# A change to a kernel

A Trainium2 kernel in raw Bass. Each change is traced through the code before it is run; then its result is given, and at the end why.

## The inputs

From the reference program:

~~~python
D_MODEL = 1024
BATCH = 1
SEQ = 256
DEPTH = 1
RET_HEADS = 4
RET_V_DIM = D_MODEL // 2 // RET_HEADS
RET_QK_DIM = RET_V_DIM // 2
RET_CHUNK = 128
ATT_HEAD_DIM = 64
ATT_HEADS = D_MODEL // 2 // ATT_HEAD_DIM
DILATED_CONFIGS = ((128, 1), (512, 4), (2048, 16))
N_EXPERTS = 16
EC_CAPACITY_FACTOR = 2
D_FF_EXPERT = 2048
RET_QK_W = RET_HEADS * RET_QK_DIM
RET_V_W = RET_HEADS * RET_V_DIM
ATT_W = ATT_HEADS * ATT_HEAD_DIM
MIX_WIDTH = RET_V_W + ATT_W
IN_PROJ_WIDTH = 2 * RET_QK_W + 2 * RET_V_W + 3 * ATT_W
RMS_EPS = 1e-6
GN_EPS = 1e-5
MASK_VALUE = -1e30
DEPTH_2 = 2
POOL_GROUPS = 4
POOL_GROUP_DIM = 128
POOL_WIDTH = POOL_GROUPS * POOL_GROUP_DIM
POOL_WINDOWS = (2, 4, 8, 16)
LRU_HEADS = 10
LRU_HEAD_DIM = 128
LRU_WIDTH = LRU_HEADS * LRU_HEAD_DIM
CONV_WIDTH = 4
LRU_C = 8.0
D_FF = 2816
EPS = 1e-6
IN_WIDTH = POOL_WIDTH + 2 * LRU_WIDTH + 2 * D_MODEL
_drawn_inputs = setup_inputs
def setup_inputs(seed=0):
    out = dict(first_inputs(seed))
    for name, value in second_inputs(seed + 1).items():
        if name != "x":
            out[name + "_2"] = value
    return out
def setup_inputs(seed=0):
    import zlib
    import numpy as np
    out = dict(_drawn_inputs(seed))
    spreads = {}
    factors = {'g_pre_mix': 3.035,
     'g_post_ffn': 8.0,
     'norm_ffn1_2': 5.054,
     'norm_mix_2': 3.944,
     'pool_b_2': 51.052,
     'conv_b_2': 3.479,
     'lru_b_a_2': 49.927,
     'lru_b_x_2': 38.147,
     'norm_ffn2_2': 5.966,
     'final_norm_2': 8.734}
    for name, (base, spread) in spreads.items():
        noise = np.random.default_rng([zlib.crc32(name.encode()), seed]).standard_normal(out[name].shape)
        drawn = base * np.exp(spread * noise) if base else spread * noise
        out[name] = __import__('jax').numpy.asarray(drawn.astype(out[name].dtype))
    for name, factor in factors.items():
        out[name] = (out[name] * factor).astype(out[name].dtype)
    return out
~~~

## The kernel

This version passes the check below. Parts that the changes do not touch are left out, as marked.

~~~python
from contextlib import ExitStack
import numpy as np
import concourse.bass as bass
from concourse import mybir
F32 = mybir.dt.float32
F32R = mybir.dt.float32r
BF16 = mybir.dt.bfloat16
I32 = mybir.dt.int32
U32 = mybir.dt.uint32
ALU = mybir.AluOpType
ACT = mybir.ActivationFunctionType
AX = mybir.AxisListType
P = 128
D = 1024
S = 256
KD = D // P
# ... lines 17 to 71 left out
    def before(self, name, turn=0):
# ... lines 73 to 136 left out
class Groups:
    def __init__(self, groups):
        self.n = {name: i for i, (name, _, _) in enumerate(groups)}
        self.engine = [e for _, e, _ in groups]
# ... lines 141 to 161 left out
    def bank_free(self, name, layer):
        waits = {}
        for b in self.banks(self.n[name]):
# ... lines 165 to 170 left out
            waits[e] = max(waits.get(e, 0), value)
        return list(waits.items())
class Splits:
# ... lines 174 to 183 left out
    def ready(self, name, unit, layer):
# ... lines 185 to 209 left out
def block_kernel(nc, a, out):
# ... lines 211 to 219 left out
    with ctx:
# ... lines 221 to 226 left out
        with nc.sbuf_tensor("ring", [P, SLOTS - OUTER_SLOTS, SLOT], F32) as ring, \
                nc.sbuf_tensor("work", [P, KD * S + WORK_AND_H_HI], F32) as work:
# ... lines 229 to 327 left out
        squares = [work[:, at:at + KD * S].rearrange("p (c t) -> p c t", c=KD) for at in (ffn_end, 0)]
# ... lines 329 to 363 left out
        psum = ctx.enter_context(nc.psum_tensor("psum", [P, 8 * 512], F32))
        bank = [psum[:, 512 * b:512 * (b + 1)] for b in range(8)]
# ... lines 366 to 395 left out
        rows_done, head_hi, head_lo = sem("rows_done"), sem("head_hi"), sem("head_lo")
# ... lines 397 to 418 left out
        x_moe_ready, y_high_ready, sq_added = sem("x_moe_ready"), sem("y_high_ready"), sem("sq_added")
# ... lines 420 to 426 left out
        l_sq, l_sum, l_ms, l_std = sem("l_sq"), sem("l_sum"), sem("l_ms"), sem("l_std")
# ... lines 428 to 441 left out
        dve_first, dve_layer = sem("dve_first"), sem("dve_layer")
# ... lines 443 to 486 left out
        def _(sp):
            def load(name, dst, src, turn=None):
# ... lines 489 to 492 left out
                else:
                    sp.wait_ge(tile_done[s], ring_plan.before(name, turn))
                    sp.sem_inc(slot_granted, 1)
# ... lines 496 to 550 left out
            def expert_weights(e, tiles, turn, last=False):
# ... lines 552 to 554 left out
                for name, _, _ in tiles:
# ... lines 556 to 563 left out
                    elif kind == "down" and last and q in low_columns_loaded:
                        s = ring_plan.slot(name)
                        sp.wait_ge(tile_done[s], ring_plan.before(name, turn))
                        sp.sem_inc(slot_granted, 1)
# ... lines 568 to 590 left out
            with sp.Fori(0, LAYERS) as l:
# ... lines 592 to 599 left out
                for name, _, _, _ in layer_tiles():
# ... lines 601 to 605 left out
                    sp.sem_inc(slot_granted, 1)
# ... lines 607 to 649 left out
        def _(pool):
# ... lines 651 to 665 left out
            step(pool.tensor_tensor(mixed_gain, mixed_gain, gain_rows[:, 0, :], ALU.add))
# ... lines 667 to 669 left out
            with pool.Fori(0, LAYERS) as l:
# ... lines 671 to 674 left out
                step(pool.tensor_tensor(pool_a[:, :, 1:T], pool_u[:, :, 1:T], pool_u[:, :, 0:T - 1], ALU.add))
                step(pool.tensor_tensor(pool_b[:, 1:4, 3:T], pool_a[:, 1:4, 3:T], pool_a[:, 1:4, 1:T - 2], ALU.add))
                step(pool.tensor_tensor(pool_a[:, 2:4, 7:T], pool_b[:, 2:4, 7:T], pool_b[:, 2:4, 3:T - 4], ALU.add))
                step(pool.tensor_tensor(pool_b[:, 3:4, 15:T], pool_a[:, 3:4, 15:T], pool_a[:, 3:4, 7:T - 8], ALU.add))
                pool.sem_inc(pool_sums, 1)
                assert step.n == step.per
        @block.tensor
        def _(pe):
            pe.sem_inc(group_done, groups.total)
# ... lines 684 to 796 left out
            def win_unit(n):
# ... lines 798 to 803 left out
                if i in (1, 5):
                    pe.wait_ge(first_lo_ready, first_splits.ready(name, 1, 0))
# ... lines 806 to 813 left out
                else:
                    pe.wait_ge(first_lo_ready, first_splits.ready(name, half, 0))
# ... lines 816 to 922 left out
            for s in (6, 7):
                pe.sem_inc(tile_done[s], 1)
# ... lines 925 to 929 left out
            def wout_products(t, i, ks, opens=False, closes=False):
                name = ("wout", i)
                pe.wait_ge(first_lo_ready, first_splits.ready(name, 1, 0))
# ... lines 933 to 956 left out
            pe.sem_inc(tile_done[8], 1)
# ... lines 958 to 963 left out
            for s in (ring_plan.slot(("wout", 1)), 4, 5):
                pe.sem_inc(tile_done[s], 1)
# ... lines 966 to 1000 left out
            pe.sem_inc(tile_done[SPARE], 1)
# ... lines 1002 to 1129 left out
                                   start=(j == 0 and c % 2 == 0), stop=True, skip_group_check=True)
                    if c % 2:
                        mm.then_inc(moe_done, 1)
            for e in range(AHEAD):
                expert(e, e, 0)
            with pe.Fori(0, TURNS - 1) as turn:
                for j in range(TOGETHER):
                    expert(turn * TOGETHER + (j + AHEAD), j + AHEAD, turn)
            for j in range(TOGETHER):
                expert((TURNS - 1) * TOGETHER + (j + AHEAD), j + AHEAD, TURNS - 1, j == TOGETHER - 1)
            def keep_warm(dst, w, n):
                for _ in range(n):
                    pe.matmul(dst[:, 0:S], w[:, 0, 0:P], w[:, 0, 0:S], start=True, stop=True)
            def mean_square(n, buffer):
                pe.wait_ge(l_sum, n)
                pe.matmul(bank[6][:, 0:S], mean_d[:].broadcast_to([P, P]), squares[buffer][:, 0, :],
                          start=True, stop=True).then_inc(l_ms, 1)
            pe.wait_ge(head_lo, KD + 1)
            keep_warm(bank[2], hi_unit(("upa", 0, 0), 0), 34)
            for l in range(LAYERS):
                def tile(name, k, n):
                    pe.wait_ge(loaded[ring_plan.slot(name)], ring_plan.loaded(name, l))
                    return slot_view(name, k, n)
                def open_group(name):
                    for e, n in groups.bank_free(name, l):
                        pe.wait_ge(emptied[e], n)
                    return bank[groups.bank(name)]
                def h_both(k):
                    low = h_lo_[:, S * k:S * (k + 1)]
                    return bass.AP(low.tensor, low.offset, [low.ap[0], (KD * S + WORK, 2), (1, S)])
                def paired_passes(group, tile_name, unit):
                    open_group(group)
                    pe.wait_ge(lo_ready, splits.ready(tile_name, unit, l))
                    w_hi, w_lo = hi_unit(tile_name, unit), lo_unit(tile_name, unit)
                    for b in range(2):
                        dst, cols = bank[groups.bank(group) + b], slice(P * b, P * (b + 1))
                        for k in range(KD):
                            pe.matmul(dst, w_hi[:, k, cols], h_both(k), start=(k == 0), stop=False)
                    for b in range(2):
                        dst, cols = bank[groups.bank(group) + b], slice(P * b, P * (b + 1))
                        for k in range(KD):
                            mm = pe.matmul(dst[:, 0:S], w_lo[:, k, cols], h_hi_[:, S * k:S * (k + 1)], start=False,
                                           stop=(k == KD - 1))
                    mm.then_inc(group_done, 1)
                def wait_emptied(name):
                    e, n = groups.emptied(name, l)
                    pe.wait_ge(emptied[e], n)
                def three_passes(group, tile_name, unit, hi, lo, blocks, before_k=None, first=0):
                    dst = open_group(group)
                    pe.wait_ge(lo_ready, splits.ready(tile_name, unit, l))
                    n_k = parts_of(tile_name)[0]
                    w_hi, w_lo = hi_unit(tile_name, unit), lo_unit(tile_name, unit)
                    for b in range(blocks):
                        out_b, cols = dst[:, S * b:S * (b + 1)], slice(P * (first + b), P * (first + b + 1))
                        for k in range(n_k):
                            if before_k and b == 0:
                                before_k(k)
                            tokens = slice(S * k, S * (k + 1))
                            pe.matmul(out_b, w_hi[:, k, cols], hi[:, tokens], start=(k == 0), stop=False)
                            pe.matmul(out_b, w_hi[:, k, cols], lo[:, tokens], start=False, stop=False)
                            mm = pe.matmul(out_b, w_lo[:, k, cols], hi[:, tokens], start=False, stop=(k == n_k - 1))
                    mm.then_inc(group_done, 1)
                def project(group, tile_name, unit):
                    three_passes(group, tile_name, unit, h_hi_, h_lo_, 2)
                def first_projections(names, tile_name, i):
                    dst = [open_group(name) for name in names]
                    pe.wait_ge(lo_ready, splits.ready(tile_name, 1, l))
                    for b in range(2):
                        if b:
                            mean_square(3 * l + (i + 1), i == 2)
                        cols = slice(P * b, P * (b + 1))
                        order = [(k, q) for k in range(KD) for q in range(2)]
                        for k, q in order if b == 0 else sorted(order, key=lambda kq: kq[1]):
                            if b == 0 and q == 0:
                                pe.wait_ge(h_lo_ready, l * 24 + (8 * i + k + 1))
                            w_hi, w_lo = hi_unit(tile_name, q), lo_unit(tile_name, q)
                            out_b, tokens = dst[q][:, S * b:S * (b + 1)], slice(S * k, S * (k + 1))
                            pe.matmul(out_b, w_hi[:, k, cols], h_hi_[:, tokens], start=(k == 0), stop=False)
                            pe.matmul(out_b, w_hi[:, k, cols], h_lo_[:, tokens], start=False, stop=False)
                            mm = pe.matmul(out_b, w_lo[:, k, cols], h_hi_[:, tokens], start=False, stop=(k == KD - 1))
# ... lines 1210 to 1219 stand in the diff
                    names, tile_name = (("a", f, 0), ("a", f, 1)), ("upa", f, 0)
                    for name in names:
# ... lines 1222 to 1233 stand in the diff
                                    dst, cols = bank[groups.bank(names[q]) + b], slice(P * b, P * (b + 1))
                                    pe.matmul(dst, w_hi[:, k, cols], h_both(k), start=(k == 0), stop=False)
                                    mm = pe.matmul(dst[:, 0:S], w_lo[:, k, cols], h_hi_[:, S * k:S * (k + 1)],
                                                   start=False, stop=(k == KD - 1))
                                if k == KD - 1:
                                    mm.then_inc(group_done, 1)
                                    if q == 0:
                                        square_of_chunk(7, 8).then_inc(l_ms, 1)
                        return
                    pe.wait_ge(lo_ready, splits.ready(tile_name, 1, l))
                    first, second = slice(0, P), slice(P, 2 * P)
                    split_at = KD - 2 if i == 2 else KD - 1
                    for ks in (range(split_at), range(split_at, KD)):
                        for k in ks:
                            pe.wait_ge(h_lo_ready, l * 24 + (8 * i + k + 1))
                            for q in range(2):
                                pe.matmul(bank[groups.bank(names[q])], hi_unit(tile_name, q)[:, k, first], h_both(k),
                                          start=(k == 0), stop=False)
                        for q in range(2):
                            for k in ks:
                                pe.matmul(bank[groups.bank(names[q])][:, 0:S], lo_unit(tile_name, q)[:, k, first],
                                          h_hi_[:, S * k:S * (k + 1)], start=False, stop=(k == KD - 1))
                    mean_square(3 * l + (i + 1), i == 2)
                    for q in range(2):
                        dst = bank[groups.bank(names[q]) + 1]
                        for k in range(KD):
                            pe.matmul(dst, hi_unit(tile_name, q)[:, k, second], h_both(k), start=(k == 0), stop=False)
                        for k in range(KD):
                            mm = pe.matmul(dst[:, 0:S], lo_unit(tile_name, q)[:, k, second], h_hi_[:, S * k:S * (k + 1)],
                                           start=False, stop=(k == KD - 1))
                        mm.then_inc(group_done, 1)
                def ffn(f, i):
                    first_pairs(f, i)
                    for j in range(5):
                        for kind, part in (("upa", "a"), ("upb", "b")):
                            for q in range(2):
                                if j or kind == "upb":
                                    paired_passes((part, f, 2 * j + q), (kind, f, j), q)
                    paired_passes(("a", f, 10), ("upab", f), 0)
                    paired_passes(("b", f, 10), ("upab", f), 1)
                    def u_chunk(k):
                        if k % 2 == 0:
                            pe.wait_ge(u_lo_ready, l * 22 + (11 * f + k // 2 + 1))
                    def u_both(k):
                        low = u_lo[:, S * k:S * (k + 1)]
                        return bass.AP(low.tensor, low.offset, [low.ap[0], (FK * S + 4 * 512, 2), (1, S)])
                    for c in range(KD):
                        name = ("dn", f, c)
                        dst = open_group(name)
                        pe.wait_ge(lo_ready, splits.ready(name, 0, l))
                        w_hi, w_lo = hi_unit(name, 0), lo_unit(name, 0)
                        run = 2 if c == 0 else FK
                        for first in range(0, FK, run):
                            ks = range(first, first + run)
                            for k in ks:
                                if c == 0:
                                    u_chunk(k)
                                pe.matmul(dst, w_hi[:, k, :], u_both(k), start=(k == 0), stop=False)
                            for k in ks:
                                mm = pe.matmul(dst[:, 0:S], w_lo[:, k, :], u_hi[:, S * k:S * (k + 1)], start=False,
                                               stop=(k == FK - 1))
                        mm.then_inc(group_done, 1)
                ffn(0, 0)
                for i in (1, 2):
                    for q in range(2):
                        if i == 1:
                            if q == 0:
                                first_projections((("lru", 0), ("lru", 1)), ("proj", 1), 1)
                        else:
                            project(("lru", 2 * (i - 1) + q), ("proj", i), q)
                project(("lru", 4), ("proj", 3), 0)
                project(("gelu", 0), ("proj", 3), 1)
                def per_head(name, w, first, src, heads):
                    dst = open_group(name)
                    for b, hd in enumerate(heads):
                        mm = pe.matmul(dst[:, S * b:S * (b + 1)], w[:, first + hd, :], src[:, hd, :],
                                       start=True, stop=True)
                    mm.then_inc(group_done, 1)
                def recurrence_gates(q):
                    pe.wait_ge(v_ready, l * 5 + (q + 1))
# ... lines 1314 to 1358 left out
            pe.wait_ge(l_sum, 3 * LAYERS + 1)
            for t in range(TT):
                mm = pe.matmul(bank[6][:, t:t + 1], squares[0][:, 0, P * t:P * (t + 1)], mean_d[:], start=True, stop=True)
            mm.then_inc(l_ms, 1)
        @block.scalar
        def _(act):
# ... lines 1365 to 1388 left out
            def head_high(k):
# ... lines 1390 to 1395 left out
                act.copy(ring_r[:, SPLIT_SLOTS + first_splits.hi_slot(name), part],
                         ring[:, ring_plan.slot(name), part]).then_inc(head_hi, 1)
# ... lines 1398 to 1405 left out
            act.sem_inc(first_hi_ready, 2)
# ... lines 1407 to 1562 left out
            act.sem_inc(y_ready, 1)
            act.sem_inc(y_high_ready, 1)
            act.sem_inc(gT_ready, 1)
# ... lines 1566 to 1611 left out
            for part in (slice(2048, 3072), slice(3072, 4096)):
                act.copy(ring_r[:, s, part], ring[:, ring_plan.slot(name), part]).then_inc(head_hi, 1)
            def next_input(k, gain, buffer):
                act.activation(h_hi[:, k, :], x[:, k, :], ACT.Identity, scale=gain).then_inc(h_hi_ready, 1)
                act.activation(squares[buffer][:, k, :], x[:, k, :], ACT.Square).then_inc(l_sq, 1)
            def layer_root(n, buffer):
                act.wait_ge(l_ms, n)
                act.activation(squares[buffer][:, 1, :], bank[6][:, 0:S], ACT.Sqrt, bias=EPS).then_inc(l_std, 1)
            for k in range(KD):
                act.wait_ge(x_moe_ready, k + 1)
# ... lines 1622 to 1624 left out
            act.sem_inc(emptied["act"], groups.per["act"])
# ... lines 1626 to 1776 left out
        def _(dve):
# ... lines 1778 to 1780 left out
            step(dve.tensor_reduce(first_rows[:], ident[:, 0::32], AX.X, ALU.add))
# ... lines 1782 to 1794 left out
            for dilation in (4, 16):
                step(dve.tensor_scalar(keep.bitcast(I32), relint, dilation - 1, None, ALU.bitwise_and))
                step(dve.scalar_tensor_tensor(out=mult_, in0=keep.bitcast(I32), scalar=0.0, in1=mult_,
                                              op0=ALU.is_equal, op1=ALU.add))
            step(dve.tensor_scalar(negdist_, mult_, 0.0, NEG, ALU.is_equal, ALU.mult))
            step(dve.tensor_tensor(negdist_, negdist_, dist, ALU.subtract))
            def modulation(i):
# ... lines 1802 to 1806 left out
                if i >= 2:
                    dve.wait_ge(modT_done, {3: 2, 4: 4, 6: 6, 8: 7, 9: 7, 10: 8, 11: 8}.get(i, i - 1))
# ... lines 1809 to 1814 left out
            def modulation_columns(i):
# ... lines 1816 to 1820 left out
                elif i in (7, 9):
                    dve.wait_ge(router_loaded, 48)
                    s = KD * (i // 2 - 3)
                    dve.tensor_tensor(mod[:, 24 + s:24 + s + KD], half[:, 0:KD], bias_wide[:, s:s + KD],
                                      ALU.add).then_inc(mod_ready, 1)
                else:
                    at = fo["b_ada"] + 4 * i
                    out_cols = mod[:, 4 * i:4 * i + 4]
                    step(dve.tensor_reduce(out_cols, half.rearrange("p (c n) -> p c n", n=P)[:, :, 0::32], AX.X, ALU.add))
                    dve.tensor_tensor(out_cols, out_cols, first_cols[:, at:at + 4], ALU.add).then_inc(mod_ready, 1)
            def split_first(name, units=(0, 1)):
                for unit in units:
                    dve.wait_ge(first_hi_ready, first_splits.ready(name, unit, 0))
# ... lines 1834 to 1845 left out
            dve.scalar_tensor_tensor(out=gains[:, 0, :], in0=mod[:, 8:16], scalar=1.0,
                                     in1=first_cols[:, fo["g_pre_mix"]:fo["g_pre_mix"] + KD], op0=ALU.add,
# ... lines 1848 to 1850 left out
            def head_low(k):
                name = ("win", 3)
                dve.wait_ge(head_hi, k + 1)
# ... lines 1854 to 1856 left out
            for k in range(KD):
                step(dve.tensor_scalar(h[:, k, :], mixin[:, k, :], gains[:, 0, k:k + 1], mod[:, k:k + 1], ALU.mult, ALU.add))
# ... lines 1859 to 1861 left out
            dve.sem_inc(first_lo_ready, 2)
# ... lines 1863 to 1877 left out
            def layer_constants():
                dve.wait_ge(softexp_ready, 2)
                step(dve.tensor_scalar(soft[:, 2, :], soft[:, 1, :], 2.0, None, ALU.add))
# ... lines 1881 to 1884 left out
                for n in (17, 15, 13, 11, 9, 7, 5, 3):
                    step(dve.scalar_tensor_tensor(out=soft[:, 4, :], in0=soft[:, 4, :], scalar=1.0 / n, in1=soft[:, 3, :],
                                                  op0=ALU.add, op1=ALU.mult))
                step(dve.scalar_tensor_tensor(out=soft[:, 4, :], in0=soft[:, 4, :], scalar=1.0, in1=soft[:, 2, :],
                                              op0=ALU.add, op1=ALU.mult))
                step(dve.tensor_scalar(soft[:, 5, :], decay_in[:], -1.0, 0.0, ALU.mult, ALU.max))
                step(dve.scalar_tensor_tensor(out=soft[:, 5, :], in0=soft[:, 4, :], scalar=2.0, in1=soft[:, 5, :],
                                              op0=ALU.mult, op1=ALU.add))
# ... lines 1893 to 1914 left out
            def att_scores(hd):
                dve.wait_ge(att_scored, hd // 2 + 1)
                sc = s_att[:, hd % 2].rearrange("p t s -> p (t s)")
                step(dve.scalar_tensor_tensor(out=sc, in0=negdist_, scalar=2.0 ** -(hd + 1), in1=bank[4 + hd % 2],
                                              op0=ALU.mult, op1=ALU.add))
                dve.tensor_reduce(att_max[:, hd % 2, :], s_att[:, hd % 2], AX.X, ALU.max,
                                  negate=True).then_inc(att_max_ready, 1)
            def att_sums(hd):
# ... lines 1923 to 1925 left out
                for t in range(TT):
                    ins = dve.tensor_tensor_reduce(p_att[:, hd % 2, t, :], s_att[:, hd % 2, t, :], mult_[:, S * t:S * (t + 1)],
                                                   1.0, 0.0, ALU.mult, ALU.add, att_sum[:, hd % 2, t:t + 1])
                step(ins)
                dve.reciprocal(att_inv[:, hd % 2, :], att_sum[:, hd % 2, :]).then_inc(att_inv_ready, 1)
            def values_centred(t):
# ... lines 1932 to 1936 left out
                step(dve.tensor_reduce(rv_sum, heads, AX.X, ALU.add))
                dve.scalar_tensor_tensor(out=rv[:, t, :].rearrange("p (h v) -> p h v", h=RET_HEADS),
                                         in0=rv_sum.unsqueeze(2).broadcast_to([P, RET_HEADS, P]), scalar=-1.0 / P, in1=heads,
                                         op0=ALU.mult, op1=ALU.add).then_inc(rv_ready, 1)
# ... lines 1941 to 1946 left out
            def router_weights():
                dve.wait_ge(mod_ready, 8)
                step(dve.scalar_tensor_tensor(out=gain2, in0=mod[:, 32:40], scalar=1.0, in1=gain_wide, op0=ALU.add,
# ... lines 1950 to 1954 left out
                for n in (4, 2, 1):
                    ins = dve.tensor_tensor(router_shift[:, 0:n, :], router_shift[:, 0:n, :], router_shift[:, n:2 * n, :],
                                            ALU.add)
# ... lines 1958 to 2036 left out
            def gain(i, at, name, plus):
                return dve.scalar_tensor_tensor(out=gains[:, i, :], in0=mod[:, at:at + KD], scalar=plus,
                                                in1=first_cols[:, fo[name]:fo[name] + KD], op0=ALU.add, op1=ALU.mult)
# ... lines 2040 to 2051 left out
            def mean_and_eps(t):
                dve.wait_ge(squares_done, TT + (3 if t else 1))
                dve.tensor_scalar(ms_col[:, 3 * t:3 * t + 1], ms_col[:, 3 * t:3 * t + 1], EPS, None,
                                  ALU.add).then_inc(mixed_taken, 1)
            def add_mixed(t):
                rstd = inverse(2 * t)
                dve.wait_ge(mixed_taken, 3 * t + 3)
                for half in range(2):
                    def columns_of(row):
                        return row.rearrange("p (q k) -> p q k", k=KD)[:, :, 4 * half:4 * half + 4]
                    dve.scalar_tensor_tensor(out=columns_of(x_t[:, t, :]), in0=columns_of(gated), scalar=rstd,
                                             in1=columns_of(x_t[:, t, :]), op0=ALU.mult, op1=ALU.add).then_inc(x_added, 1)
            def token_logits(t):
                dve.wait_ge(logits_done, t + 1)
                step(dve.scalar_tensor_tensor(out=logits[:, t, :], in0=bank[7 - 2 * t][:, 0:E], scalar=inv_col[:, 2 * t + 1:2 * t + 2],
                                              in1=shift_row, op0=ALU.mult, op1=ALU.add))
# ... lines 2068 to 2104 left out
            step(dve.tensor_copy(topf, topi))
            def spread_of(first, n):
                dve.tensor_tensor(spread[:, first:first + n, :],
                                  ident[0:E, first:first + n].unsqueeze(2).broadcast_to([E, n, CAP]),
                                  topf.unsqueeze(1).broadcast_to([E, n, CAP]), ALU.mult).then_inc(spread_ready, 1)
            def scaled_onehots(t, src, cols):
                return dve.tensor_scalar(scaled_onehot[:, t, cols], src[:, cols], t_col[:, t:t + 1],
                                         inv_col[:, 2 * t + 1:2 * t + 2], ALU.is_equal, ALU.mult)
            first_cap, later_caps = slice(0, CAP), slice(CAP, E * CAP)
            spread_of(0, 1)
            dve.wait_ge(index_done, 1)
            for t in range(TT):
                ins = scaled_onehots(t, bank[3], first_cap)
            ins.then_inc(onehot_ready, 1)
            spread_of(1, E - 1)
            dve.wait_ge(onehot_ready, 1)
            step(dve.tensor_scalar(onehot[:, :, first_cap], scaled_onehot[:, :, first_cap], 0.0, None, ALU.is_gt))
            dve.wait_ge(aff_ready, 2)
            def later_onehots():
                dve.wait_ge(index_done, 2)
                for t in range(TT):
                    ins = scaled_onehots(t, bank[1], later_caps)
                ins.then_inc(onehot_ready, 1)
                dve.wait_ge(onehot_ready, 2)
                dve.tensor_scalar(onehot[:, :, later_caps], scaled_onehot[:, :, later_caps], 0.0, None,
                                  ALU.is_gt).then_inc(onehot_ready, 1)
                dve.wait_ge(onehot_ready, 3)
            def expert(e, j, turn, last=False):
                for q in range(FB):
                    dve.wait_ge(xe_done, FB * e + (q + 1))
                    for k in (2 * q, 2 * q + 1):
                        ins = dve.tensor_scalar(xe[:, k, :], bank[2 + q % 2][:, CAP * k:CAP * (k + 1)], gain2[:, k:k + 1],
                                                mod[:, 24 + k:25 + k], ALU.mult, ALU.add)
                    ins.then_inc(xe_ready, 1)
                    if j == 0 and q == 1:
                        later_onehots()
                dve.wait_ge(gT_ready, e + 1)
                dve.tensor_tensor(weighted_.rearrange("p (t g c) -> p t g c", t=TT, g=4),
                                  onehot[:, :, bass.ds(e * CAP, CAP)].unsqueeze(2).broadcast_to([P, TT, 4, CAP]),
                                  aff[:, :, bass.ds(e, 1)].unsqueeze(3).broadcast_to([P, TT, 4, CAP]),
                                  ALU.mult).then_inc(weighted_ready, 1)
                name = ("up", FB - 1, j)
                dve.wait_ge(tile_done[ring_plan.slot(name)], ring_plan.done(name, turn))
                dve.wait_ge(silu_ready, e + 1)
                dve.tensor_tensor(hidden, silu_gate, bank[1], ALU.mult).then_inc(hidden_ready, 1)
                name = ("down", FB - 1, j)
                if last:
                    dve.wait_ge(sq_ready, 2)
                    dve.tensor_tensor(h[:, 0:2, :], h[:, 0:2, :], h[:, 2:4, :], ALU.add).then_inc(sq_added, 1)
                    dve.wait_ge(tile_done[ring_plan.slot(name)], ring_plan.done(name, turn))
                    for part in (0, 256):
                        dve.tensor_copy(y_part[:, 512 + part:768 + part], bank[3][:, part:part + 256]).then_inc(y_high_ready, 1)
                    return
                dve.wait_ge(tile_done[ring_plan.slot(name)], ring_plan.done(name, turn))
                dve.tensor_copy(y_part[:, 512:1024], bank[3]).then_inc(y_high_ready, 1)
            for e in range(AHEAD):
                expert(e, e, 0)
            def layer_constants(l, step):
                step(dve.tensor_copy(lc[:, 0:n_layer], layer_cols[:, bass.ds(l * n_layer, n_layer)]))
                step(dve.tensor_copy(lc[:, n_layer:n_layer + HEADS], nsp8[:, 0, bass.ds(l * HEADS, HEADS)]))
                step(dve.tensor_copy(lc[:, n_layer + HEADS:], nsp8[:, 1, bass.ds(l * HEADS, HEADS)]))
                dve.tensor_copy(next_gain[:], layer_cols[:, bass.ds(l * n_layer + n_layer, KD)]).then_inc(cols_layer, 1)
            layer_constants(0, step)
            with dve.Fori(0, TURNS - 1) as turn:
                for j in range(TOGETHER):
                    expert(turn * TOGETHER + (j + AHEAD), j + AHEAD, turn)
            for j in range(TOGETHER):
                expert((TURNS - 1) * TOGETHER + (j + AHEAD), j + AHEAD, TURNS - 1, j == TOGETHER - 1)
            def split(name, turn, units=None):
                for unit in units or range(dict(splits.tiles)[name]):
                    dve.wait_ge(hi_ready, splits.ready(name, unit, turn))
                    dve.tensor_tensor(lo_unit(name, unit), raw_unit(name, unit), hi_unit(name, unit).bitcast(F32),
                                      ALU.subtract).then_inc(lo_ready, 1)
            name = ("upa", 0, 0)
            s, at = SPLIT_SLOTS + splits.hi_slot(name), ring_plan.slot(name)
            def first_low_part(q):
                part = slice(1024 * q, 1024 * (q + 1))
                dve.tensor_tensor(ring_r[:, at, part], ring[:, at, part], ring_r[:, s, part].bitcast(F32),
                                  ALU.subtract).then_inc(head_lo, 1)
            dve.wait_ge(tile_done[s], ring_plan.end_of_experts[s])
# ... lines 2185 to 2190 stand in the diff
            def low(n, k, gain):
                dve.wait_ge(h_hi_ready, 8 * n + (k + 1))
                dve.scalar_tensor_tensor(out=h_lo[:, k, :], in0=x[:, k, :], scalar=gain, in1=h_hi[:, k, :].bitcast(F32),
                                         op0=ALU.mult, op1=ALU.subtract).then_inc(h_lo_ready, 1)
            def add_square(n, k, buffer):
                sq = squares[buffer]
                dve.wait_ge(l_sq, 8 * n + (k + 1))
                ins = dve.tensor_tensor(sq[:, 0, :], sq[:, 0, :], sq[:, k, :], ALU.add)
                if k == KD - 1:
                    ins.then_inc(l_sum, 1)
                else:
                    step(ins)
            scaled_moe = y_part.rearrange("p (c t) -> p c t", c=4)
            for b in range(4):
                pair = scaled_moe[:, 2 * (b % 2):2 * (b % 2) + 2, :]
                if b >= 2:
                    dve.wait_ge(x_moe_ready, 2 * (b - 1))
                step(dve.tensor_tensor(pair, moe_acc[:, 2 * b:2 * b + 2, :],
                                       rstd_row[:].unsqueeze(1).broadcast_to([P, 2, S]), ALU.mult))
# ... lines 2210 to 2226 stand in the diff
                step = Steps(dve, dve_layer, 56, l)
                def done(name):
                    dve.wait_ge(group_done, groups.done(name, l))
                    return bank[groups.bank(name)]
                def wait_emptied(name):
                    e, n = groups.emptied(name, l)
                    dve.wait_ge(emptied[e], n)
                def norm(n, buffer):
                    dve.wait_ge(l_std, n)
                    step(dve.reciprocal(rstd_row[:], squares[buffer][:, 1, :]))
                def scaled(dst, group):
                    src = done(group).rearrange("p (c t) -> p c t", c=2)
                    dve.tensor_tensor(dst, src, rstd_row[:].unsqueeze(1).broadcast_to([P, 2, S]),
                                      ALU.mult).then_inc(emptied["dve"], 1)
                def scaled_flat(dst, group):
                    scaled(dst.rearrange("p (c t) -> p c t", c=2), group)
                def ffn(f, i, after, gain):
                    def both_halves(dst, name):
                        done(name)
                        first = 512 * groups.bank(name)
                        src = psum[:, first:first + 1024].rearrange("p (c b t) -> p c t b", c=2, b=2)
                        dve.tensor_reduce(dst.rearrange("p (c t) -> p c t", c=2), src, AX.X,
                                          ALU.add).then_inc(emptied["dve"], 1)
                    def scale(j):
                        wait_emptied(("a", f, j))
                        part = silu_a[:, j % 4, :].rearrange("p (c t) -> p c t", c=2)
                        dve.tensor_tensor(part, part, rstd_row[:].unsqueeze(1).broadcast_to([P, 2, S]),
                                          ALU.mult).then_inc(a_ready, 1)
                    def gate(j):
                        wait_emptied(("b", f, j))
                        dve.wait_ge(silu_done, l * 22 + (11 * f + j + 1))
                        part = u_[:, 512 * j:512 * (j + 1)]
                        dve.tensor_tensor(part, part, silu_a[:, j % 4, :], ALU.mult).then_inc(u_ready, 1)
                    def a_pair(first, end):
                        for j in range(first, end):
                            both_halves(silu_a[:, j % 4, :], ("a", f, j))
                        for j in range(first, end):
                            scale(j)
                    def b_pair(first, end):
                        for j in range(first, end):
                            both_halves(u_[:, 512 * j:512 * (j + 1)], ("b", f, j))
                        for j in range(first, end):
                            gate(j)
                    def u_low(j):
                        dve.wait_ge(u_hi_ready, l * 22 + (11 * f + j + 1))
                        part = slice(512 * j, 512 * (j + 1))
                        dve.tensor_tensor(u_lo[:, part], u_[:, part], u_hi[:, part].bitcast(F32),
                                          ALU.subtract).then_inc(u_lo_ready, 1)
                    for j in range(5):
                        split(("upb", f, j), l)
                        if j == 0:
                            norm(3 * l + (i + 1), i == 2)
                        a_pair(2 * j, 2 * j + 2)
                        if j:
                            u_low(2 * j - 2)
                            u_low(2 * j - 1)
                        split(("upa", f, j + 1) if j < 4 else ("upab", f), l)
                        b_pair(2 * j, 2 * j + 2)
                    split(("dn", f, 0), l)
                    a_pair(10, 11)
                    u_low(8)
                    u_low(9)
                    b_pair(10, 11)
                    u_low(10)
                    n = 3 * l + (i + 1)
                    for c in range(KD):
                        if c + 1 < KD:
                            split(("dn", f, c + 1), l)
                        elif after:
                            split(after, l + 1 if f else l)
                        if c:
                            low(n, c - 1, gain(c - 1))
                        if c >= 2:
                            add_square(n, c - 1, 0)
                        src = done(("dn", f, c))
                        out_c = scaled_out[:, c % 2, :]
                        dve.tensor_reduce(out_c, src.rearrange("p (b t) -> p t b", b=2), AX.X, ALU.add).then_inc(emptied["dve"], 1)
                        wait_emptied(("dn", f, c))
                        step(dve.scalar_tensor_tensor(out=out_c, in0=out_c, scalar=0.5, in1=rstd_row[:],
                                                      op0=ALU.mult, op1=ALU.mult))
                        dve.tensor_tensor(x[:, c, :], x[:, c, :], out_c, ALU.add).then_inc(l_x, 1)
# ... lines 2308 to 2314 left out
                else:
                    dve.sem_inc(dve_layer, 3)
# ... lines 2317 to 2320 left out
                def conv(g):
                    dve.wait_ge(v_base, l * 5 + (g + 1))
                    for k in range(TAPS - 1):
                        for c in (2 * g, 2 * g + 1):
                            ins = dve.scalar_tensor_tensor(
                                out=v[:, c, :], in0=upad[:, c, k:k + S], scalar=lc[:, cw + HEADS * k + c:cw + HEADS * k + c + 1],
                                in1=v[:, c, :], op0=ALU.mult, op1=ALU.add)
# ... lines 2328 to 2366 left out
                for g in range(2):
                    src = done(("pmix", g))
                    for b in range(2):
                        c = 2 * g + b
                        ins = dve.tensor_scalar(pool_mix[:, c, :], src[:, S * b:S * (b + 1)],
                                                lc[:, lo["pool_b"] + c:lo["pool_b"] + c + 1],
                                                lc[:, lo["pool_scale"] + c:lo["pool_scale"] + c + 1], ALU.add, ALU.mult)
# ... lines 2374 to 2385 left out
                dve.scalar_tensor_tensor(out=r_, in0=decay_sq, scalar=1.0, in1=r_, op0=ALU.add,
# ... lines 2387 to 2396 left out
                dve.tensor_tensor_scan(v_, decay_, i_, 0.0, ALU.mult, ALU.add).then_inc(scan_done, 1)
# ... lines 2398 to 2415 left out
                def gated_sum(c):
# ... lines 2417 to 2420 left out
                    dve.tensor_tensor(gs[:, 8 + c, :], gs[:, 8 + c, :], gs[:, c, :], ALU.add).then_inc(z_ready, 1)
# ... lines 2422 to 2436 left out
                for i in range(2):
                    if i:
                        split(("upa", 1, 0), l)
                    for q in (2 * i, 2 * i + 1):
# ... lines 2441 to 2447 left out
                        dve.tensor_tensor(xs, src, xs, ALU.add).then_inc(emptied["dve"], 1)
# ... lines 2449 to 2483 left out
~~~

## The check

Each version is built for the chip and then run in the instruction-level simulator with its race detector on. The run must end, and the outputs must be finite and agree with the reference within bounds. A version can fail by a data race, a semaphore race, a deadlock, NaN or inf, wrong values, a read of memory that it has not written, or a refusal by the build. The simulator fills memory that was never written with NaN and refuses most reads of bytes that still belong to an earlier tile. The race detector takes semaphore waits and drains, with what follows from them, as order. Queue order serves between TensorE's matmuls and transposes, except in the row-tile case below; on another engine it does not order a compute instruction's write after an earlier compute instruction's read, whatever the distance. It also counts as data races, when nothing orders them, two engines on one PSUM bank and 32-partition quadrant, reads included; two matmuls from different row tiles of one tiling mode into one bank and quadrant; and two Pool instructions in which different Q7 cores both read or both write the same 16 partitions, the cores being counted from each operand's start partition. A wait on an engine's compute instruction covers its earlier compute instructions. Most reads of SBUF or PSUM bytes last written under another tensor's name are refused, padding included.

## Change 1, to the kernel above

~~~diff
--- before.py
+++ after.py
@@ -1210,10 +1210,7 @@
                             if b == 1 and k == KD - 1:
                                 mm.then_inc(group_done, 1)
                 def square_of_chunk(c, ready):
-                    if ready:
-                        pe.wait_ge(l_sq, ready)
-                    else:
-                        pe.wait_ge(l_sum, 1)
+                    pe.wait_ge(l_sq, ready)
                     return pe.matmul(bank[6][:, 0:S], mean_d[:].broadcast_to([P, P]), squares[0][:, c, :], start=(c == 0),
                                      stop=(c == KD - 1))
                 def first_pairs(f, i):
@@ -1222,12 +1219,13 @@
                         open_group(name)
                     if l == 0 and i == 0:
                         for k in range(KD):
+                            if k == 4:
+                                pe.wait_ge(x_moe_ready, k + 1)
+                            for c in {4: (0, 1), 6: (2, 3), 7: (4, 5, 6)}.get(k, ()):
+                                square_of_chunk(c, c + 1)
                             if k % 2 == 0:
                                 pe.wait_ge(head_lo, KD + k // 2 + 1)
                             pe.wait_ge(h_lo_ready, k + 1)
-                            for n, ready, c in ((5, None, 0), (5, None, 1), (6, 5, 4), (6, 6, 5), (7, 7, 6)):
-                                if k == n:
-                                    square_of_chunk(c, ready)
                             for q in range(2):
                                 w_hi, w_lo = hi_unit(tile_name, q), lo_unit(tile_name, q)
                                 for b in range(2):
@@ -2185,6 +2183,7 @@
             dve.wait_ge(first_rows_loaded, 16)
             step(dve.tensor_copy(ring_r[:, s, 0:2048], ring[:, at, 0:2048]))
             first_low_part(0)
+            first_low_part(1)
             dve.wait_ge(std_ready, TT + 1)
             step(dve.reciprocal(rstd_row[:], rstd_row[:]))
             dve.sem_inc(emptied["dve"], groups.per["dve"])
@@ -2210,17 +2209,13 @@
                 for k in (2 * b, 2 * b + 1):
                     dve.scalar_tensor_tensor(out=x[:, k, :], in0=scaled_moe[:, k % 4, :], scalar=gains[:, 3, k:k + 1],
                                              in1=xT[:, k, :], op0=ALU.mult, op1=ALU.add).then_inc(x_moe_ready, 1)
-                if b:
-                    if b >= 2:
-                        dve.wait_ge(head_hi, KD + b - 1)
+                if b >= 2:
+                    dve.wait_ge(head_hi, KD + b - 1)
                     first_low_part(b)
                 for k in (2 * b, 2 * b + 1):
                     low(0, k, layer_cols[:, lo["norm_ffn1"] + k:lo["norm_ffn1"] + k + 1])
-                if b == 2:
-                    dve.wait_ge(l_sq, 4)
-                    dve.tensor_tensor(squares[0][:, 0:2, :], squares[0][:, 0:2, :], squares[0][:, 2:4, :],
-                                      ALU.add).then_inc(l_sum, 1)
                 if b == 3:
+                    dve.sem_inc(l_sum, 1)
                     dve.sem_inc(hi_ready, 2)
                     dve.sem_inc(lo_ready, 2)
             for l in range(LAYERS):
~~~

### Trace

1. The hunks, in order.
   - `square_of_chunk`: the `l_sum` branch goes; it always waits `l_sq >= ready`.
   - `first_pairs`, layer 0, i = 0: mean-square matmuls into bank 6 now cover chunks 0 to 6 (at k = 4, 6, 7), and there is a new PE wait on `x_moe_ready`. They sit before the `head_lo` and `h_lo_ready` waits.
   - DVE prelude: `first_low_part(1)` is added after part 0 (`ring_r`, `head_lo`).
   - DVE b loop: part 1 leaves b = 1. The `l_sq >= 4` wait and the in-place add on `squares[0][:, 0:2]` go. `l_sum` is raised at b = 3 by `dve.sem_inc(l_sum, 1)`.

2. The sum itself. Before, DVE folded chunks 2, 3 into 0, 1, and PE summed 0, 1, 4, 5, 6, then 7. Now the dict gives k = 4: chunks 0, 1; k = 6: 2, 3; k = 7: 4, 5, 6. The retained `square_of_chunk(7, 8).then_inc(l_ms, 1)` adds chunk 7. Each chunk occurs once. `start=(c == 0)` falls on the first issued and `stop=(c == KD - 1)` on the last. Keys 4, 6 and 7 all occur in `range(KD)`, and the loop variable `c` overwrites nothing used later in the printed lines. The total is the same eight squares with the DVE fold replaced by PSUM accumulation, so the value closes.

3. Are the chunks written before PE reads them? ACT issues `act.activation(squares[buffer][:, k, :], ..., ACT.Square).then_inc(l_sq, 1)` after `x_moe_ready >= k + 1`. Chunk c therefore raises `l_sq` to c + 1, and PE waits exactly `c + 1`: 1, 2 at k = 4; 3, 4 at k = 6; 5, 6, 7 at k = 7; 8 at the end. Chunks 0 to 3 now come from ACT, in the same form and buffer as chunks 4 to 7, which PE already took directly. Operand type and space are unchanged.

4. Does starting bank 6 at k = 4 instead of k = 5 clash with a reader? `moe_acc` is accumulated by matmuls with `start=(j == 0 and c % 2 == 0)`, so it is in PSUM, two chunks per bank. Its exact banks are left out. The old code is informative: its first matmul waited for `l_sum >= 1`, raised within b = 2 and before b = 3's read of `moe_acc`. If bank 6 held the b = 3 pair, nothing would have ordered chunk 0's `start` matmul after that read, and it could have overwritten the pair before use; the old version passes. So bank 6 is read at b = 2 at the latest.

5. Is that read over when PE passes `x_moe_ready >= 5`? At k = 4 the wait is `k + 1` = 5. DVE raises it with the STT for x chunk 4 at b = 2, after `step(dve.tensor_tensor(pair, moe_acc[:, 2 * b:2 * b + 2, :], ...))`. A wait on an engine's compute instruction covers its earlier compute instructions, so the reads for b = 0, 1, 2 are done. What remains of b = 2 (the STT for x chunk 5, `low`, `first_low_part(2)`) touches SBUF only. ACT's reads of bank 6 precede its first square in its stream among the printed lines, and `l_sq >= 1` covers them. On this evidence the bank collision that the Trainium skill's PSUM page describes, which the chip does not arbitrate, does not arise here.

6. Could chunk 0's start clear an open accumulation group? The skill's PSUM page says a first matmul clears the written bits over the whole bank in the quadrants it writes. The four open a-group outputs began at k = 0. Had one been in bank 6, the old start at k = 5 would already have broken its sum; moving the start to k = 4 meets the same open groups. The bank numbers are not printed, but the old sequence settles this.

7. Does the earlier PE blocking close a cycle? PE at k = 4 waits for DVE to reach x chunk 4. DVE on the way waits on `std_ready`, `x_moe_ready >= 2` (its own) and `h_hi_ready` up to 4 (ACT). ACT's `next_input` waits on `x_moe_ready` alone in the printed lines. None of these needs k = 4's matmuls. At k = 6, `l_sq` 4 needs x chunk 3, already done. At k = 7, `l_sq` 7 needs x chunk 6 at b = 3, for which DVE first finishes b = 2: `head_hi >= KD + 1` from ACT copies and `h_hi_ready` 6. The b = 3 wait on its own `x_moe_ready >= 4` is met. PE is the consumer throughout, so no cycle is seen.

8. `first_low_part(1)` early. It reads columns 1024:2048 of `ring[:, at]` and of `ring_r[:, s]`, and writes `ring_r[:, at]`. The preceding `step(dve.tensor_copy(ring_r[:, s, 0:2048], ring[:, at, 0:2048]))` covers both halves and is stepped, so source and high part are ready and the copy's read is ordered before the write. Part 0 and part 1 are disjoint. ACT's copies take 2048:3072 and 3072:4096, also disjoint. `keep_warm` reads the high slot only.

9. Counts of `head_lo`. Parts 0, 1, 2, 3 still raise KD + 1 to KD + 4 in that order, all on DVE. PE's waits at k = 0, 2, 4, 6 are KD + 1, 2, 3, 4. Part 1 arriving sooner only satisfies k = 2 early, with its data written. At b = 2 and 3, the `head_hi` waits stay at `KD + b - 1` = KD + 1, KD + 2.

10. With part 1 gone from b = 1, is the `y_part` reuse still ordered? b = 2 overwrites the b = 0 pair after `x_moe_ready >= 2`, and b = 3 overwrites the b = 1 pair after `>= 4`. Those cover the STT reads. The removed work was never the order.

11. The bare `l_sum` increment carries no data. Does a consumer take it as data? The old consumer of value 1 is deleted. `mean_square(n)` uses n = 3l + i + 1; layer 0, i = 0 returns before it, so its first wait is 2, which needs `add_square`'s own increment at k = 7. Both increments are DVE's, so no other engine's increment can meet that wait. The final `3 * LAYERS + 1` keeps its count.

12. Loss of DVE's `l_sq >= 4` wait and of its write: does anything later lean on it? ACT's root overwrites `squares[0][:, 1, :]` only after `l_ms >= 1`, raised by chunk 7's matmul, which covers PE's reads of chunks 0 to 6. DVE's `norm` waits `l_std`, hence behind PE and all eight ACT squares. Its later updates of x and `add_square` on chunk 0 come after that, and `add_square` has its own `l_sq` wait. The removed wait served only the removed add.

13. The new waiter on `x_moe_ready` adds no increment or clear; in the printed lines the increments are DVE's eight. Waits 5 and `l_sq` 1 to 8 are cumulative on one producer each.

14. Weighing: every moved read has its own producer wait, and the removed add's arithmetic is taken over by PSUM. The riskiest access is chunk 0's write to bank 6 at k = 4, next to DVE's draining of `moe_acc`; `pe.wait_ge(x_moe_ready, k + 1)` closes it. The remaining doubt is in bank assignments and ACT lines left out. The forecast is a pass.

Verdict before the run: it passes the check (chance of passing: 93 in 100).

### Result

The version passed the check. It also gave the right result on a Trainium2 chip.

## Why change 1 passed

A near version failed with a data race:

~~~text
PsumBankConflict: PSUM bank conflict (core 0): PE WRITE(psum) and the earlier DVE READ(psum) both use PSUM bank 6, partitions 0-31, and nothing orders them: the earlier instruction is DVE instruction #448 and engine PE is only synchronized with DVE instructions through #447.
Prior Instruction I-12897 : DVE TensorTensor wait:S[x_moe_ready]>=2 out=[dt.float32@work_set+4096:[[21760, 128], [1, 512]]] in=[dt.float32@psum_set+3072:[[4096, 128], [1, 512]], dt.float32@rstd_row_set:[[256, 128], [0, 2], [1, 256]]] op=AluOpType.mult  update:S[dve_first]++1
[cut]
~~~

From that version to this one:

~~~diff
--- before.py
+++ after.py
@@ -1220,4 +1220,6 @@
                     if l == 0 and i == 0:
                         for k in range(KD):
+                            if k == 4:
+                                pe.wait_ge(x_moe_ready, k + 1)
                             for c in {4: (0, 1), 6: (2, 3), 7: (4, 5, 6)}.get(k, ()):
                                 square_of_chunk(c, c + 1)
~~~

The risky place is bank 6, where the mean-square matmuls now start at k = 4. The message shows DVE's read at psum_set+3072, which is 6 × 512, with `wait:S[x_moe_ready]>=2`. That is the b = 2 multiply of `moe_acc` into `pair`, since 2 * (b - 1) = 2.

The near version differs only by lacking `pe.wait_ge(x_moe_ready, k + 1)` at k = 4. Without it, PE at k = 4 has behind it `h_lo_ready` up to 4 and `l_sq >= 1`, which reach only b = 1's work. So PE is ordered through #447 (likely `low` for chunk 3), while the read is #448. The PE writer is likely `square_of_chunk(0, 1)`; the message does not print it.

With the line, PE waits for 5. DVE raises the fifth increment with x chunk 4, after the stepped multiply, so the b = 2 read is over. The deciding rule, in the message and in the Trainium skill's PSUM page, is that two engines on one bank and quadrant need an order, reads included. In the old kernel `pe.wait_ge(h_lo_ready, k + 1)` stood before the first square at k = 5 and already gave that order, since its value 6 comes from `low` for chunk 5 in b = 2; `pe.wait_ge(l_sum, 1)` gave it again, because `l_sum` was raised late in b = 2. The remaining squares need no fold: each is guarded by `l_sq >= c + 1`.

The trace in hindsight. The forecast was right. Step 5 decided it, resting on step 4's inference that bank 6 is read at b = 2 at the latest; the message shows it is read exactly there.

Step 5 is false in "ACT's reads of bank 6 precede its first square": the printed ACT read, in `layer_root`, follows the squares and is ordered by `act.wait_ge(l_ms, n)`. Any earlier ACT read would be in left-out lines, so that part was a guess.

Steps 4 and 6 rested on unprinted bank assignments, step 7 on ACT lines left out, step 8 on the unprinted body of `step`. The run settles the doubts about bank 6, the cycle and the moved `first_low_part(1)` for this version. The recounted `head_lo`, `l_sq` and `x_moe_ready` values agree with the code.

To carry over. When matmuls into a PSUM bank are moved earlier and a wait on another engine is dropped, find that engine's last read of the bank and check that a remaining or new wait covers that very instruction, not merely the one before it.
